# A change to a kernel

A Trainium2 kernel in raw Bass. Each change is traced through the code before it is run; then its result is given, and at the end why.

## The inputs

From the reference program:

~~~python
D_MODEL = 1024
BATCH = 1
SEQ = 512
DEPTH = 1
GRID_W = 64
CTX_LEN = 256
N_FOURIER_GROUPS = 4
FOURIER_GROUP_W = 128
FOURIER_W = N_FOURIER_GROUPS * FOURIER_GROUP_W
N_HEADS = 8
QK_NOPE = 64
QK_ROPE = 32
HEAD_QK = QK_NOPE + QK_ROPE
V_DIM = 64
Q_LORA = 256
KV_LORA = 128
MLA_W = N_HEADS * V_DIM
N_BRANCH = 2
D_FF = 4 * D_MODEL
D_IN = FOURIER_W + Q_LORA + KV_LORA + QK_ROPE + N_BRANCH * D_MODEL
ROPE_THETA = 10000.0
Q_BLOCK = 128
EPS = 1e-6
D_MIX = D_MODEL
D_CONV = D_MIX // 2
D_MLSTM = D_MIX - D_CONV
N_HEADS_2 = 4
HEAD_DIM = D_MLSTM // N_HEADS_2
CONV_WIDTH = 31
QK_CONV_WIDTH = 4
CHUNK = 128
N_GROUPS = 4
EXPERTS_PER_GROUP = 8
N_EXPERTS = N_GROUPS * EXPERTS_PER_GROUP
TOP_K = 2
D_EXPERT = D_MODEL // 2
MOE_BLOCK = 256
F_BIAS_LO = 3.0
F_BIAS_HI = 6.0
D_IN_2 = 2 * D_CONV + 4 * D_MLSTM + 2 * N_HEADS_2
_drawn_inputs = setup_inputs
def setup_inputs(seed=0):
    out = dict(first_inputs(seed))
    for name, value in second_inputs(seed + 1).items():
        if name != "x":
            out[name + "_2"] = value
    return out
def setup_inputs(seed=0):
    import zlib
    import numpy as np
    out = dict(_drawn_inputs(seed))
    spreads = {}
    factors = {'ctx': 3.928,
     'norm1_g': 4.459,
     'b_gate': 8.0,
     'q_norm_g': 8.0,
     'kv_norm_g': 8.0,
     'q_gain': 8.0,
     'k_gain': 8.0,
     'conv_b_2': 3.221,
     'conv_ln_g_2': 4.904,
     'conv_ln_b_2': 4.77,
     'qk_conv_b_2': 5.825,
     'mlstm_norm_g_2': 3.062,
     'norm_ffn_g_2': 2.908,
     'router_group_b_2': 8.0,
     'router_expert_b_2': 5.622,
     'final_norm_g_2': 2.806}
    for name, (base, spread) in spreads.items():
        noise = np.random.default_rng([zlib.crc32(name.encode()), seed]).standard_normal(out[name].shape)
        drawn = base * np.exp(spread * noise) if base else spread * noise
        out[name] = __import__('jax').numpy.asarray(drawn.astype(out[name].dtype))
    for name, factor in factors.items():
        out[name] = (out[name] * factor).astype(out[name].dtype)
    return out
~~~

## The kernel

This version passes the check below. Parts that the changes do not touch are left out, as marked.

~~~python
from contextlib import ExitStack
import concourse.bass as bass
from concourse import mybir
import numpy as np
F32 = mybir.dt.float32
FR = mybir.dt.float32r
BF = mybir.dt.bfloat16
I32 = mybir.dt.int32
U32 = mybir.dt.uint32
ALU = mybir.AluOpType
ACT = mybir.ActivationFunctionType
AX = mybir.AxisListType
P = 128
# ... lines 14 to 32 left out
def layout_constants():
    cols = {}
    n = 0
    for name, w in (("ident", 128), ("tri", 128), ("mask", 128), ("sel", 512), ("iota", 32),
# ... lines 37 to 40 left out
def constants():
    cols, n = layout_constants()
    c = np.zeros((P, n), np.float32)
    def put(name, a):
        o, w = cols[name]
        c[:a.shape[0], o:o + a.shape[1]] = a
    i = np.arange(P)
    put("ident", np.eye(P))
    put("tri", (i[:, None] < i[None, :]).astype(np.float32))
    put("mask", np.where(i[:, None] <= i[None, :], 0.0, -BIG))
# ... lines 51 to 57 stand in the diff
    ch = 2 * np.pi * ((i[:, None] * i[None, :]) % P) / P
    put("dftc", np.concatenate([np.cos(ch), np.sin(ch)], axis=1))
    put("j7", np.tile(np.arange(8), (P, 1)))
    put("pick", (i[:, None] % 32 == np.arange(2)[None, :]).astype(np.float32))
# ... lines 62 to 68 left out
    slots = np.zeros((P, 136), np.float32)
# ... lines 70 to 77 left out
    at, n = {}, 0
    for name, w in VECTORS:
        at[name] = n
        n += w
    return at, n
def unit_table():
    units, at = [], {}
    def put(key, w, k0, k1, n0, n1):
        at.setdefault(key, []).append(len(units))
        units.append((w, k0, k1, n0, n1))
    def mod(j):
        for half in range(2):
            put(("mod", j), "ada_w", 4 * half, 4 * half + 4, 512 * j, 512 * j + 512)
    def wide(key, w, k0, k1, n0, n1, step=256):
        for n in range(n0, n1, step):
            put(key, w, k0, k1, n, min(n + step, n1))
    for j, h in FIRST_ROWS:
        put(("mod", j), "ada_w", 0, 8, 512 * j + 256 * h, 512 * j + 256 * h + 256)
# ... lines 96 to 98 left out
    put("dft", "dfts", 0, 2, 0, 1024)
    wide("wf", "w_fourier", 0, 4, 0, 1024, 512)
# ... lines 101 to 140 left out
    def done(self, *key):
        if key == (None,):
            return None, 0
        if not self.real:
            return None, 0
        name, n = self.value[key]
        return self.sem(name), n
class Engine:
# ... lines 149 to 152 left out
    def inc(self, *key, on=None):
        return self.book.up(f"{self.name}_{on}" if on else self.s, 1, (self.name,) + key if key else None)
# ... lines 155 to 159 left out
    def land(self, sem, *key):
        return self.book.up("dma_" + sem, 16, ("dma",) + (key or (sem,)))
    def wait_ge(self, sem, value):
        if sem is not None and value > 0 and self.seen.get(id(sem), 0) < value:
            self.e.wait_ge(sem, value)
            self.seen[id(sem)] = value
class Bank:
    def __init__(self, i, t, before):
        self.i, self.t, self.before = i, t, before
# ... lines 169 to 173 left out
        self.at = {}
# ... lines 175 to 185 left out
        self.at[key] = b
# ... lines 187 to 191 left out
def program(nc, A, out):
    ctx = ExitStack()
    with ctx:
        build(nc, A, out, ctx)
def build(nc, A, out, ctx):
    def sb(name, shape, dt=F32):
        return ctx.enter_context(nc.sbuf_tensor(name, shape, dt))
# ... lines 199 to 211 stand in the diff
    def C(name):
        o, w = ccols[name]
        return cst[:, o:o + w]
    ident = C("ident")
    columns, width = vector_columns()
# ... lines 217 to 223 stand in the diff
    eps, warm = sb("eps", [P, 1]), sb("warm", [P, 1])
    z32 = sb("z32", [P, 32])
    rcol = sb("rcol", [P, 16])
    wifs = sb("wifs", [P, 8, 40], FR)
    wifH, wifL = wifs[:, :, 0:36], wifs[:, :, 4:40]
    z4, mp, dec, nml = sb("z4", [4, 128]), sb("mp", [4, 8]), sb("dec", [4, 4]), sb("nml", [4, 4])
    acol, wcol, dbc, ecol = (sb(n, [P, 4, 4]) for n in ("acol", "wcol", "dbc", "ecol"))
    rb = sb("rb", [P, 36])
    ovi = sb("ovi", [1, 16], I32)
    idt, gsl = sb("idt", [P, NBLK], U32), sb("gsl", [P, NBLK])
# ... lines 234 to 240 stand in the diff
    rst = at("rst", O_RST, [512])
    mod_sum = {j: (sqs, rst)[j % 2] for j in range(4, 12)}
    xT = at("xT", 0, [DK, T])
    hH, hL = at("hH", O_HH, [DK, T], FR), at("hL", O_HH + 4096, [DK, T], FR)
# ... lines 245 to 260 left out
    half_ring = [Place(O_HL + 4096 * i) for i in (2, 0, 1)]
    units = []
    FIRST_RAW = {n: O_HL + 2048 * n for n in range(6)}
# ... lines 264 to 304 left out
    for i, (name, k0, k1, n0, n1) in enumerate(table):
# ... lines 306 to 315 left out
        if i in WINOGRAD:
# ... lines 317 to 320 left out
            first = (half_ring[0].off - O_HL) // 1024 + 7 * c
# ... lines 322 to 366 left out
    hcH, hcL = at("hcH", PH + 8192, [8, 256], FR), at("hcL", PH + 10240, [8, 256], FR)
# ... lines 368 to 373 left out
    fmH, fmL = at("fmH", PH + 8192, [4, 512], FR), at("fmL", PH + 10240, [4, 512], FR)
    ga = at("ga", PH + 8192, [8, 512])
    attH, attL = at("attH", PH + 4096, [4, 512], FR), at("attL", PH + 6144, [4, 512], FR)
# ... lines 377 to 382 left out
    QH = [at("QH", o, [512], FR) for o in (PH + 15872, O_HH + 7680)] * 4
    QL = [at("QL", o, [512], FR) for o in (PH + 15360, O_HL + 11264)] * 4
    ropet = at("ropet", PH + 5632, [4, 64])
    kt, qt = at("kt", O_HL, [6, 768]), at("qt", O_HL + 4608, [4, 768])
    KH = [at("KH", O_HL + 8192 + 768 * i, [768], FR) for i in range(2)] * 4
    KL = [at("KL", O_HL + 9728 + 768 * i, [768], FR) for i in range(2)] * 4
    KH[0], KL[0] = at("KH", O_RAW, [768], FR), at("KL", O_RAW + 768, [768], FR)
    krr, Gb = at("krr", O_HL + 7680, [6, 32]), at("Gb", PH + 5888, [2, 32])
    mxs = at("mxs", PH + 16400, [2, 2, 4])
    ssk, ssq = at("ssk", O_HL + 7936, [6, 8]), at("ssq", O_HL + 7984, [4, 8])
    krss = at("krss", O_HL + 8016, [6])
    wkvb = at("wkvb", PH + 15232, [1024])
    UH, UL = at("UH", PH, [8, 512], FR), at("UL", PH + 4096, [8, 512], FR)
    TH = [at("TH", PH + 8192 + 2048 * i, [4, 256], FR) for i in range(4)]
    TL = [at("TL", PH + 9216 + 2048 * i, [4, 256], FR) for i in range(4)]
# ... lines 398 to 400 left out
    p1s, u2s, w34 = rst[:, 0:256], rst[:, 256:512], sqs.rearrange("p (i t) -> p i t", i=2)
# ... lines 402 to 409 left out
    vN, og = at("vN", PH + 12432, [4, 512]), at("og", PH + 14480, [4, 512])
    wif = at("wif", PH + 16528, [8, 8])
    sg = acc
    lsq = [scr[:, 0, :], scr[:, 1, :], at("lsq", O_HL + 8192, [512]), at("lsq", O_HL + 8704, [512])]
# ... lines 414 to 423 stand in the diff
    z = [at("z", PH + 6264 + 512 * h, [512]) for h in range(4)]
    qi = [qkc[:, h, :] for h in range(4)]
    kw = [at("kw", PH + 6264 + 512 * h, [4, 128]) for h in range(4)]
    wr = at("wr", PH + 8192, [8, 36])
    fgb = at("fgb", PH + 11264, [1024])
    gdiag, R1 = at("gdiag", PH + 12288, [8, 128]), at("R1", PH + 11264, [8, 128], FR)
# ... lines 430 to 442 left out
    O12, Ot, e8 = tmp("O12", 2, 4, 32), tmp("Ot", 8, 32, dt=FR), tmp("e8", 2, 4, 32)
    Og, Og8 = tmp("Og", 8, 64, dt=FR), e8.rearrange("p k i c -> p (k i) c")
    O8 = O12.rearrange("p k i c -> p (k i) c")
    O1, O2, e2 = O12[:, 0], O12[:, 1], e8[:, 0]
    gk, dd = sb("gk", [P, 2, 4]), tmp("dd", 4)
# ... lines 448 to 454 left out
    R1o = at("R1o", O_HL + 8192, [8, 128], FR)
# ... lines 456 to 458 left out
    xH = [at("xH", O_HH + 1024 * i, [8, 128], FR) for i in range(2)]
    xL = [at("xL", O_HH + 2048 + 1024 * i, [8, 128], FR) for i in range(2)]
    aH = [at("aH", O_HH + 4096 + 512 * i, [4, 128], FR) for i in range(2)]
    aL = [at("aL", O_HH + 5120 + 512 * i, [4, 128], FR) for i in range(2)]
# ... lines 463 to 468 left out
    Y, Ysq = at("Y", O_HL, [4, 1024]), at("Ysq", O_HL + 4096, [4, 1024])
# ... lines 470 to 473 left out
    def wx(u, m0, mw, hi, lo, n0=0, n1=T, nk=8):
        prs = []
# ... lines 476 to 482 left out
    def mm(e, o, prs, by):
        for i, (l, r) in enumerate(prs):
            ins = e.matmul(o, l, r, start=(i == 0), stop=(i == len(prs) - 1))
        ins.then_inc(*by)
# ... lines 487 to 502 left out
    def pe_program(p):
# ... lines 504 to 520 left out
        def mod_columns(i):
# ... lines 522 to 527 left out
            ins.then_inc(*p.inc("modT", "first", i))
        def mod_total(j):
# ... lines 530 to 535 left out
            ins.then_inc(*p.inc("modT", j))
# ... lines 537 to 547 left out
        def spread(s, width, freed, hold=False):
# ... lines 549 to 552 left out
            e.matmul(b.t[:, 0:width], one1[:, :], r[:, 0:width], start=True, stop=True).then_inc(*p.inc("spread", s))
# ... lines 554 to 586 left out
        def spread_half(n, h):
# ... lines 588 to 590 left out
            e.matmul(b.t[:, 0:256], one1[:, :], rst[:, hs(h)], start=True, stop=True).then_inc(*p.inc("spread", n, *part(h)))
        def last_two(name, n, hi, lo, norm):
            u = units[n]
            p.wait_ge(*done("dve", "lo", n))
            def some(m, h, k0, k1):
# ... lines 596 to 599 left out
                for k in range(k0, k1):
                    prs = tri((u.hi[:, k, m0:m0 + 128], u.lo[:, k, m0:m0 + 128]), (hi[:, k, hs(h)], lo[:, k, hs(h)]))
# ... lines 602 to 628 left out
        def by_k(name, ns, ms, hi, lo, nk, ready, freed, out_=None):
# ... lines 630 to 635 left out
            for k in range(nk):
                p.wait_ge(*done(*ready(k)))
                for b, m in zip(bs, ms):
                    u, m0 = units[ns[(m - ms[0]) // per]], (m % per) * 128
                    prs = tri((u.hi[:, k, m0:m0 + 128], u.lo[:, k, m0:m0 + 128]), (hi[:, k, :], lo[:, k, :]))
# ... lines 641 to 657 left out
        def first(k, between=None):
# ... lines 659 to 665 left out
            for b, (key, mw, u, m0, _) in zip(bs, heads_):
# ... lines 667 to 669 left out
                prs = tri((u.hi[:, k, m0:m0 + mw], u.lo[:, k, m0:m0 + mw]), (hH[:, k, :], hL[:, k, :]))
# ... lines 671 to 711 left out
        for g in range(4):
# ... lines 713 to 719 left out
            e.matmul(b.t[0:1, 128:256], fE[:, g, 1, 0:1], C("dftc")[:, 0:128], start=True, stop=True).then_inc(
# ... lines 721 to 943 left out
        for ch in range(4):
# ... lines 945 to 955 left out
            for c, n in enumerate(U_UP[ch]):
# ... lines 957 to 963 left out
                for mi in range(2):
# ... lines 965 to 967 left out
                    mm(e, b.t[:, :], wx(u, mi * 128, 128, hH, hL), p.inc("up", ch, m))
# ... lines 969 to 974 left out
        first = [(("ig",), 36, lambda k: (wifH[:, k, :], wifL[:, k, :]), ("act", "lf0"))]
        first += [(("cg", m), 128, lambda k, m=m: (u.hi[:, k, 128 * m:128 * m + 128], u.lo[:, k, 128 * m:128 * m + 128]),
                   ("act", "cg", m)) for m in range(2)]
        bs = [ps.take(key, freed) for key, _, _, freed in first]
# ... lines 979 to 982 left out
        first_by_halves([(b, key, mw, w) for b, (key, mw, w, _) in zip(bs, first)], 6)
        p.also("use", U_CG[0])
        def product(name, n, m, by):
# ... lines 986 to 989 left out
            mm(e, b.t[:, :], wx(u, (m % 2) * 128, 128, hH, hL), p.inc(name, m))
# ... lines 991 to 993 left out
            for m in range(2 if name == "cg" else 0, 2 * len(ns)):
                product(name, ns[m // 2], m, by)
        b = ps.take(("cols",), ("dve", "cols"))
        p.wait_ge(*done("dve", "negM"))
        p.wait_ge(*done("act", "em"))
        p.wait_ge(*done(*b.before))
        for c in range(4):
            sl = slice(c * 128, (c + 1) * 128)
            e.transpose(b.t[:, 4 * c:4 * c + 4], aa[:, sl], ident[0:4, 0:4])
            e.transpose(b.t[:, 16 + 4 * c:20 + 4 * c], ws[:, sl], ident[0:4, 0:4])
            e.transpose(b.t[:, 48 + 4 * c:52 + 4 * c], em[:, sl], ident[0:4, 0:4])
        for h in range(4):
            ins = e.matmul(b.t[:, 32 + 4 * h:36 + 4 * h], C("sel")[0:4, h * 128:(h + 1) * 128], dec[:, :], start=True, stop=True)
        ins.then_inc(*p.inc("cols"))
        p.stage("mlstm")
        taps = iter(range(MIXED, 31))
        def convolve(n):
            for _ in range(n):
# ... lines 1012 to 1019 left out
                if j == 30:
                    ps.drop(b)
# ... lines 1022 to 1040 stand in the diff
            for c in range(4):
                sl = slice(c * 128, (c + 1) * 128)
                ins = e.matmul(b.t[:, sl], qkc[:, 4 + h, sl], qkc[:, h, sl], start=True, stop=True)
            ins.then_inc(*p.inc("S", h))
        def keys(h):
            b = ps.take(("kT", h), ("act", "kw", h))
            p.wait_ge(*done(*b.before))
            for c in range(4):
# ... lines 1049 to 1056 stand in the diff
            p.wait_ge(*done("act", "vN", 1, 3))
            p.wait_ge(*done(*b.before))
            for c in range(3):
                e.matmul(b.t[:, c * 128:(c + 1) * 128], kw[h][:, c, :], vN[:, c, h * 128:(h + 1) * 128], start=True, stop=True)
                ins = e.matmul(b.t[:, 384 + c:510 + c], kw[h][:, c, :], one1[:, 0:126], start=True, stop=True)
            ins.then_inc(*p.inc("St", h))
        def numerator(h):
# ... lines 1064 to 1071 left out
            for c in range(4):
                sl = slice(c * 128, (c + 1) * 128)
                ins = e.matmul(b.t[:, sl], vN[:, c, h * 128:(h + 1) * 128], Wm[h][:, sl], start=True, stop=(c == 0))
# ... lines 1075 to 1077 left out
            for c in range(4):
                sl = slice(c * 128, (c + 1) * 128)
                o = bd.t[:, 4 * h + c:4 * h + c + 1]
                ins = e.matmul(o, Wm[h][:, sl], one1[:, 0:1], start=(h == 0 and c == 0), stop=False)
# ... lines 1082 to 1086 left out
        def centred(h):
# ... lines 1088 to 1090 left out
            e.matmul(b.t[:, :], C("center"), z[h], start=True, stop=True).then_inc(*p.inc("zc", h))
# ... lines 1092 to 1290 left out
        def down(x, between=None):
# ... lines 1292 to 1294 left out
            for h in range(2):
# ... lines 1296 to 1298 left out
                for q in range(2):
                    p.wait_ge(*done(*bs[q].before))
                    for k in range(2):
                        kk = 2 * h + k
                        prs = tri((aH[r][:, kk, :], aL[r][:, kk, :]),
# ... lines 1304 to 1333 left out
    def act_program(p):
# ... lines 1335 to 1353 left out
        def row(i):
            p.wait_ge(*done("pe", "use", i))
            if i > 1:
                p.wait_ge(*done("pe", "modT", "first", i - 2))
            o = 256 * (i % 2)
            e.activation(rowbuf[:, o:o + 256], ps["mod", i].t[:, 0:256], ACT.Copy).then_inc(*p.inc("row", i))
# ... lines 1360 to 1362 left out
        def root(n):
# ... lines 1364 to 1366 left out
            e.activation(rcol[:, 4 * place:4 * place + nt], ps["norm", n].t[:, 0:nt], ACT.Sqrt, bias=eps[:, :]).then_inc(
                *p.inc("rs", n))
        def square_next(n, d, src, *before):
            p.wait_ge(*done("dve", "sqa", n, d - 2) if d > 2 else done(*before))
            e.activation(scr[:, d % 2, :] if d else sqs[:, :], src, ACT.Square).then_inc(*p.inc("sq", n, d))
        def root_next(n):
            e.activation(warm[:, :], eps[:, :], ACT.Sqrt).then_inc(*p.inc("warm", n))
        def squares(n, src, d0=0, d1=8):
            width = NORMS[n][1]
            for d in range(d0, d1):
# ... lines 1377 to 1380 left out
                e.activation(scr[:, d % 2, 0:width] if d else sqs[:, 0:width], src(d), ACT.Square).then_inc(*p.inc("sq", n, d))
        def rounded(n, ds, width, shift, hi):
            for d in ds:
                p.wait_ge(*done("dve", "ns", n, d))
                if shift:
                    e.activation(hi(d), scr[:, d % 2, 0:width], ACT.Identity, bias=shift(d)).then_inc(*p.inc("nh", n, d))
                else:
                    e.activation(hi(d), scr[:, d % 2, 0:width], ACT.Copy).then_inc(*p.inc("nh", n, d))
        def copy(out_, in_, by):
            e.activation(out_, in_, ACT.Copy).then_inc(*by)
        p.stage("start")
        e.dma_start(vec[:, :], A["vec"]).then_inc(*p.land("vec"))
        e.dma_start(cst, A["cst"]).then_inc(*p.land("cst"))
# ... lines 1394 to 1407 left out
        def rounded_pair(d):
            p.wait_ge(*done("dve", "mod", "first", d + 1))
# ... lines 1410 to 1441 left out
        copy(kvraw[:, 512:768], ps["kv", 512].t[:, 0:256], p.inc("kv", 512))
        p.wait_ge(*done("pe", "kr", 512))
        copy(kr[:, 512:768], ps["kr", 512].t[0:32, 0:256], p.inc("kr", 512))
# ... lines 1445 to 1456 left out
        for g in range(4):
            p.wait_ge(*done("pe", "fb", g))
            copy(fmH[:, g, :], ps["fb", g].t[:, :], p.inc("fm", g))
        p.wait_ge(*done("pe", "use", U_DFT[0]))
        e.dma_start(wqb, A["w_qb"]).then_inc(*p.land("wq"))
        e.dma_start(ropet, A["rope"]).then_inc(*p.land("rope"))
        e.dma_start(Gb, A["gain_rows"].rearrange("p (j c) -> p j c", j=2)).then_inc(*p.land("Gb"))
        e.dma_start(wkvb, A["w_kvb"]).then_inc(*p.land("wk"))
        for half, n in enumerate(U_WF):
            use(n)
            for m in range(4 * half, 4 * half + 4):
                p.wait_ge(*done("pe", "wf", m))
                p.wait_ge(*done("dve", "np", 4, 0))
                copy(y[:, m, :], ps["wf", m].t[:, :], p.inc("y", m))
        p.stage("gates")
        def gate_of_attention(m):
            p.wait_ge(*done("pe", "g", m))
            e.activation(ga[:, m - 8, :], ps["g", m].t[:, :], ACT.Sigmoid, bias=col("b_gate", m)).then_inc(*p.inc("g", m))
        for i, n in enumerate(U_G[0:7]):
# ... lines 1476 to 1478 left out
            for m in (2 * i, 2 * i + 1):
# ... lines 1480 to 1485 left out
                else:
                    p.wait_ge(*done("dve", "yg", m - 2))
                e.activation(scr[:, m % 2, :], ps["g", m].t[:, :], ACT.Sigmoid, bias=col("b_gate", m)).then_inc(*p.inc("g", m))
# ... lines 1489 to 1495 stand in the diff
        for i in range(4):
            for q, nh in ((0, 5), (1, 3)):
# ... lines 1498 to 1506 left out
            e.activation(ssq[:, i, :], ssq[:, i, :], ACT.Sqrt, bias=eps[:, :], scale=1.0 / 96).then_inc(*p.inc("qrt", i))
        def ones(h):
            e.activation(KH[h][96:97, :], one1[96:97, 0:1].broadcast_to([1, 768]), ACT.Copy).then_inc(*p.inc("ones", h))
        p.wait_ge(*done("dve", "use", U_MOD[11][1]))
        ones(0)
        for i in range(6):
# ... lines 1513 to 1522 left out
            e.activation(ssk[:, i, :], ssk[:, i, :], ACT.Sqrt, bias=eps[:, :], scale=1.0 / 96).then_inc(*p.inc("krt", i))
# ... lines 1524 to 1571 left out
        def project_normed(name, ns, norm, before, shift):
# ... lines 1573 to 1583 left out
            def root_half(h):
                p.wait_ge(*done("pe", "sum", norm, 7, *part(h)))
                e.activation(rcol[:, 2 * h:2 * h + 2], ps[("norm", norm) + part(h)].t[:, 0:2], ACT.Sqrt, bias=eps[:, :]).then_inc(
                    *p.inc("rs", norm, *part(h)))
            def rounded_half(ds, h):
                for d in ds:
                    p.wait_ge(*done("dve", "ns", norm, d, *part(h)))
                    if shift:
                        e.activation(hH[:, d, hs(h)], scr[:, d % 2, hs(h)], ACT.Identity, bias=shift(d)).then_inc(
# ... lines 1593 to 1606 left out
        p.wait_ge(*done("pe", "modT", 11))
# ... lines 1608 to 1616 left out
        def ready(last):
            while step[0] < len(STEPS) and STEPS[step[0]][2] <= last:
# ... lines 1619 to 1628 left out
                copy(hi, block_source(n, j), p.inc("high", n, j))
# ... lines 1630 to 1637 left out
        def seven(ch, c, n):
# ... lines 1639 to 1646 left out
            copy(p1s, ps["a", ch, c].t[:, 0:256], p.inc("p1s", ch, c))
# ... lines 1648 to 1653 left out
        for ch in range(4):
            for c, n in enumerate(U_UP[ch]):
# ... lines 1656 to 1659 left out
                for m in (2 * c, 2 * c + 1):
# ... lines 1661 to 1664 left out
                    copy(UH[:, m, :], scr[:, m % 2, :], p.inc("uh", ch, m))
            if ch < 3:
                for c, n in enumerate(U_DN[ch]):
                    ready(STEP_AT[n] + 11)
                    if ch == 0 and c < 2:
                        for i in (2 * c, 2 * c + 1):
                            p.wait_ge(*done("pool", "t", i))
                            copy(TH[i], tsum[i], p.inc("th", i))
            else:
                project_normed("dn3", U_DN[3], 6, lambda m: ("dve", "ul", 3, 6 + m), None)
        convert(U_CG[1])
        p.stage("mix")
        ahead = 1
# ... lines 1678 to 1683 stand in the diff
        p.wait_ge(*done("pe", "spread", 6))
        e.activation(t0_, lf, ACT.Abs).then_inc(*p.inc("t0", 0))
        p.wait_ge(*done("act", "t0", 0))
        e.activation(t0_, t0_, ACT.Exp, scale=-1.0).then_inc(*p.inc("t0", 1))
        p.wait_ge(*done("act", "t0", 1))
        e.activation(t0_, t0_, ACT.Ln, bias=one1[0:4, 0:1]).then_inc(*p.inc("t0", 2))
        for m in range(4):
            p.wait_ge(*done("pe", "cg", m))
            e.activation(sg[:, m, :], ps["cg", m].t[:, :], ACT.Sigmoid, bias=bcol(4 + m)).then_inc(*p.inc("cg", m))
        use(U_CA[0])
        for c in range(4):
            sl = slice(c * 128, (c + 1) * 128)
            p.wait_ge(*done("dve", "negM"))
            e.activation(wi[:, sl], Mm[:, sl], ACT.Exp, bias=mp[:, c:c + 1]).then_inc(*p.inc("wi", c))
            e.activation(ws[:, sl], aa[:, sl], ACT.Exp, bias=Mm[:, c * 128 + 127:c * 128 + 128]).then_inc(*p.inc("ws", c))
# ... lines 1699 to 1704 stand in the diff
            p.wait_ge(*done("dve", "qkc", m - 2) if m > 1 else done("dve", "nl", 6, 6 + m))
            e.activation(scr[:, m % 2, :], qkc[:, m, :], ACT.Sigmoid).then_inc(*p.inc("qks", m))
        for c, n in enumerate(U_QK):
            use(n)
            for m in (2 * c, 2 * c + 1):
                p.wait_ge(*done("pe", "qk", m))
                p.wait_ge(*done("pool", "z2"))
                e.activation(qkp[:, m, 3:515], ps["qk", m].t[:, :], ACT.Identity, bias=bcol(8 + m)).then_inc(*p.inc("qk", m))
# ... lines 1713 to 1717 left out
        def value(c, i):
            p.wait_ge(*done("pe", "vN", c, i))
            copy(vN[:, i, c * 256:(c + 1) * 256], ps["vN", c, i].t[:, 0:256], p.inc("vN", c, i))
# ... lines 1721 to 1730 left out
        def gate(m):
            p.wait_ge(*done("pe", "og", m))
            e.activation(og[:, m, :], ps["og", m].t[:, :], ACT.Sigmoid, bias=bcol(20 + m)).then_inc(*p.inc("og", m))
        def centred(h):
            p.wait_ge(*done("pe", "zc", h))
            e.activation(z[h], ps["zc", h].t[:, :], ACT.Square).then_inc(*p.inc("zs", h))
            copy(Wm[h], ps["zc", h].t[:, :], p.inc("zc", h))
# ... lines 1738 to 1758 left out
        e.activation(acc[:, 3, :], ps["conv",].t[:, :], ACT.Identity, bias=col("conv_b_2", 3)).then_inc(*p.inc("conv"))
# ... lines 1760 to 1783 left out
        e.activation(rcol[:, 0:4], ps["norm", 11].t[:, :].rearrange("p (i c) -> p i c", i=4)[:, :, 0], ACT.Sqrt,
                     bias=eps[:, :]).then_inc(*p.inc("rs", 11))
        e.activation(warm[:, :], eps[:, :], ACT.Sigmoid).then_inc(*p.inc("warm", "s"))
        head(1)
        for m in range(4):
            p.wait_ge(*done("dve", "lg", m))
            p.wait_ge(*done("dve", "ls", m - 2) if m > 1 else done("pe", "sum", 11, m))
            e.activation(scr[:, m % 2, :], acc[:, m, :], ACT.Sigmoid, bias=col("conv_ln_b_2", m)).then_inc(*p.inc("lsg", m))
# ... lines 1792 to 1801 left out
        e.dma_start(wr, A["w_r"]).then_inc(*p.land("wr"))
        e.dma_start(rb[:, :], A["b_r"]).then_inc(*p.land("rb"))
        e.dma_start(slots, A["slots"]).then_inc(*p.land("slots"))
# ... lines 1805 to 1829 left out
        e.activation(rcol[:, 0:4], ps["norm", 12].t[:, :].rearrange("p (i c) -> p i c", i=4)[:, :, 0], ACT.Sqrt,
                     bias=eps[:, :], scale=0.125).then_inc(*p.inc("rs", 12))
# ... lines 1832 to 1887 left out
        for x in range(NEXP - 1):
            if x == 8:
                p.wait_ge(*done("pe", "tab", 1))
                e.dma_start(fgb, A["final_rows"]).then_inc(*p.land("fg"))
# ... lines 1892 to 1915 left out
        def rooted(i):
            e.activation(fs[:, 4 + i:5 + i], fs[:, i:i + 1], ACT.Sqrt, bias=eps[:, :], scale=1.0 / 1024).then_inc(
# ... lines 1918 to 1923 left out
    def dve_program(p):
        e = p.e
        ahead, at_ = 2, [0]
        def convert(n):
# ... lines 1928 to 1932 left out
            e.tensor_tensor(u.lo, u.raw, u.hi.bitcast(F32), ALU.subtract).then_inc(*p.inc("lo", n, on="lo"))
# ... lines 1934 to 1936 left out
        def mod(i):
            j, h = FIRST_ROWS[i]
            o = 4 * j + 2 * h
            p.wait_ge(*done("pe", "modT", "first", i))
            TT(modc[:, o:o + 2, :], ps["modT", "first", i].t[:, 0:4].rearrange("p (c q) -> p c q", c=2),
               cols("ada_b", 48)[:, o:o + 2].unsqueeze(2).broadcast_to([P, 2, 2]), ALU.add, "mod", "first", i)
        def mod_row(j):
            dst = mod_sum[j]
            if j > 5:
                p.wait_ge(*done("pe", "modT", j - 2))
# ... lines 1947 to 1961 left out
        def mod_whole(j):
            p.wait_ge(*done("pe", "modT", j))
# ... lines 1964 to 1989 left out
        def normed(n, src, gain, shift, hi, lo, before, d0=0, d1=8, between=None):
            nd, width, _, _ = NORMS[n]
            b = ps["spread", n]
            def tail(d):
                p.wait_ge(*done("act", "nh", n, d))
                if shift:
                    e.scalar_tensor_tensor(out=lo(d), in0=scr[:, d % 2, 0:width], scalar=shift(d), in1=hi(d).bitcast(F32),
                                           op0=ALU.add, op1=ALU.subtract).then_inc(*p.inc("nl", n, d))
                else:
                    e.tensor_tensor(lo(d), scr[:, d % 2, 0:width], hi(d).bitcast(F32), ALU.subtract).then_inc(
# ... lines 2000 to 2017 left out
        def copy(out_, in_, by):
            e.tensor_copy(out_, in_).then_inc(*by)
        def TT(out_, a, b, op, *key):
            e.tensor_tensor(out_, a, b, op).then_inc(*p.inc(*key))
# ... lines 2022 to 2034 left out
        def scale(d):
            p.wait_ge(*done("dve", "mod", "first", d))
# ... lines 2037 to 2154 left out
        def prepare(h):
            if h > 1:
                p.wait_ge(*done("pe", "st", h - 2, 5))
            for j0, w in ((0, 512), (4, 256)):
                sl = slice(j0 * 128, j0 * 128 + w)
                p.wait_ge(*done("act", "khh", h, j0))
                e.scalar_tensor_tensor(out=KL[h][0:96, sl], in0=ps["kh", h, j0].t[0:96, 0:w], scalar=col("k_gain")[0:96],
                                       in1=KH[h][0:96, sl].bitcast(F32), op0=ALU.mult, op1=ALU.subtract).then_inc(
                    *p.inc("kl", h, j0))
            p.wait_ge(*done("act", "qhh", h))
            e.scalar_tensor_tensor(out=QL[h][0:96, :], in0=ps["qh", h].t[0:96, :], scalar=col("q_gain")[0:96],
                                   in1=QH[h][0:96, :].bitcast(F32), op0=ALU.mult, op1=ALU.subtract).then_inc(*p.inc("ql", h))
# ... lines 2167 to 2231 left out
        def last_two(name, n, scale, before, norm, gain, shift):
# ... lines 2233 to 2261 left out
            def lower_half(d, h):
                p.wait_ge(*done("act", "nh", norm, d, *part(h)))
                if shift:
                    e.scalar_tensor_tensor(out=hL[:, d, hs(h)], in0=scr[:, d % 2, hs(h)], scalar=shift(d),
                                           in1=hH[:, d, hs(h)].bitcast(F32), op0=ALU.add, op1=ALU.subtract).then_inc(
                        *p.inc("nl", norm, d, *part(h)))
                else:
                    e.tensor_tensor(hL[:, d, hs(h)], scr[:, d % 2, hs(h)], hH[:, d, hs(h)].bitcast(F32), ALU.subtract).then_inc(
# ... lines 2270 to 2297 left out
        def project(name, ns, scale, before, norm=None, gain=None, shift=None, coming=None, behind=None):
# ... lines 2299 to 2340 left out
        def lower_pair(ch, c):
            p.wait_ge(*done("act", "us", ch, c))
            e.tensor_tensor(UL[:, 2 * c:2 * c + 2, :], scr[:, :, :], UH[:, 2 * c:2 * c + 2, :].bitcast(F32),
                            ALU.subtract).then_inc(*p.inc("ul", ch, 2 * c))
# ... lines 2345 to 2368 left out
        def lower_sum(i):
            p.wait_ge(*done("act", "th", i))
            TT(TL[i], tsum[i], TH[i].bitcast(F32), ALU.subtract, "tl", i)
# ... lines 2372 to 2391 left out
        e.scalar_tensor_tensor(out=lf, in0=lf, scalar=0.0, in1=t0_, op0=ALU.min, op1=ALU.subtract).then_inc(*p.inc("lf"))
# ... lines 2393 to 2398 left out
        TT(aa, ig, bc, ALU.subtract, "aa")
        for c in range(4):
# ... lines 2401 to 2403 left out
            e.tensor_tensor_scan(Mm[:, sl], aa[:, sl], aa[:, sl], mp[:, c:c + 1], ALU.max, ALU.max).then_inc(*p.inc("Ms", c))
            p.wait_ge(*done("dve", "Ms", c))
            TT(mp[:, c + 1:c + 2], bc[:, l:l + 1], Mm[:, l:l + 1], ALU.add, "mp", c)
        p.wait_ge(*done("dve", "mp", 3))
        TT(em, bc, Mm, ALU.add, "em")
        p.wait_ge(*done("dve", "em"))
        TS(Mm, Mm, -1.0, None, ALU.mult, key=("negM",))
        taps = iter([(m, j) for m in range(4) for j in range(31 if m < 3 else MIXED)])
        def convolve(n):
            for _ in range(n):
# ... lines 2414 to 2417 left out
                    e.tensor_scalar(acc[:, m, :], up[:, m, 0:512], wc, col("conv_b_2", m), ALU.mult, ALU.add).then_inc(
                        *p.inc("conv", m, j))
                else:
# ... lines 2421 to 2426 stand in the diff
            for m in (2 * c, 2 * c + 1):
                p.wait_ge(*done("pe", "ca", m))
                p.wait_ge(*done("act", "cg", 3))
                p.wait_ge(*done("pool", "z1"))
# ... lines 2431 to 2436 stand in the diff
                                   in1=scr[:, m % 2, :], op0=ALU.mult, op1=ALU.mult).then_inc(*p.inc("qkc", m))
        for c, n in enumerate(U_QK):
            use(n)
# ... lines 2440 to 2457 left out
        copy(acol[:, :, :], b.t[:, 0:16].rearrange("p (c h) -> p c h", c=4), p.inc())
        copy(wcol[:, :, :], b.t[:, 16:32].rearrange("p (c h) -> p c h", c=4), p.inc())
        copy(ecol[:, :, :].rearrange("p h c -> p c h"), b.t[:, 48:64].rearrange("p (c h) -> p c h", c=4), p.inc())
        copy(dbc[:, :, :], b.t[:, 32:48].rearrange("p (h c) -> p h c", h=4), p.inc("cols"))
        def weights(h):
            p.wait_ge(*done("dve", "cols"))
            p.wait_ge(*done("pe", "nm", h))
            for c in range(4):
                sl = slice(c * 128, (c + 1) * 128)
                ins = e.scalar_tensor_tensor(out=Wm[h][:, sl], in0=ps["nm", h].t[:, sl], scalar=acol[:, c, h:h + 1],
                                             in1=C("mask"), op0=ALU.add, op1=ALU.add)
            ins.then_inc(*p.inc("wm", h))
        def queries(h):
# ... lines 2471 to 2473 left out
            p.wait_ge(*done("pe", "wi", h))
            TT(qi[h], qkc[:, h, :], ps["wi", h].t[:, :], ALU.mult, "qi", h)
        def states(h):
            b = ps["St", h]
            p.wait_ge(*done("pe", "St", h))
            copy(St[h][:, 0, :], b.t[:, 0:128], p.inc())
            copy(nst[:, h, 0:1], b.t[:, 384:385], p.inc("St", h, 1))
# ... lines 2481 to 2710 left out
        def lower_a(x):
            r = x % 2
            p.wait_ge(*done("act", "aH", x))
            TT(aL[r], ps["ea", x].t[:, :].rearrange("p (d c) -> p d c", d=4), aH[r].bitcast(F32), ALU.subtract, "aL", x)
# ... lines 2715 to 2747 left out
    def pool_program(p):
# ... lines 2749 to 2751 left out
        for t, v in ((oneD, 1.0 / 1024), (oneQ, 1.0 / 256), (oneK, 1.0 / 128), (one1, 1.0), (one5, 1.0 / 512), (eps, EPS)):
            ins = e.memset(t[:, :], v)
        ins.then_inc(*p.inc("one"))
        e.memset(z32[:, :], 0.0).then_inc(*p.inc("z32"))
# ... lines 2756 to 2761 stand in the diff
            e.tensor_tensor(heads(kt[:, i, :], 8)[:, :, 64:96], krr[:, i:i + 1, :].broadcast_to([P, 8, 32]),
                            ssk[:, i, :].unsqueeze(2).broadcast_to([P, 8, 32]), ALU.mult).then_inc(*p.inc("kr", i))
        def q_scale(i):
# ... lines 2765 to 2794 left out
        sub(f1, f1, h11[0], ALU.subtract, "t1")
        sub(f1, f1, h11[1], ALU.subtract, "t", 0)
        sub(f2, h22[0], f1, ALU.subtract, "t2")
        sub(f2, f2, h22[1], ALU.add, "t", 1)
        p.wait_ge(*done("dve", "tl", 0))
        sub(f1, f2, h11[0], ALU.subtract, "t3")
        sub(f1, f1, h11[1], ALU.subtract, "t", 2)
        p.wait_ge(*done("dve", "tl", 1))
        sub(f2, h21[0], f2, ALU.subtract, "t4")
# ... lines 2804 to 2806 left out
        for n in WINOGRAD:
# ... lines 2808 to 2810 left out
            for name, out_, a, b, op in (("s1", S1, a21, a22, ALU.add), ("s2", S2, S1, a11, ALU.subtract),
                                         ("s3", S3, a11, a21, ALU.subtract), ("s4", S4, a12, S2, ALU.subtract)):
                if last:
                    p.wait_ge(*done(*block_low(last, BLOCKS.index(name))))
                sub(out_, a, b, op, name, n)
# ... lines 2816 to 2821 stand in the diff
        for j in range(MIXED, 31):
            if j > MIXED + 1:
                p.wait_ge(*done("pe", "conv", j - 2))
# ... lines 2825 to 2827 left out
        e.tensor_copy(triB, C("tri")).then_inc(*p.inc("tri"))
        e.tensor_copy(oneB, one1[:, :]).then_inc(*p.inc("bf"))
        p.stage("moe")
        def gather(x):
# ... lines 2832 to 2841 left out
            e.indirect_dma_start(out=xg[r], out_offset=None, in_=hd_[:, :],
                                 in_offset=bass.IndirectOffsetOnAxis(ap=idt[:, x:x + 1], axis=0), bounds_check=T - 1,
                                 oob_is_err=False).then_inc(*p.land("xg%d" % r, "xg", x))
        for x in range(4):
            gather(x)
        for x in range(NEXP - 2):
# ... lines 2848 to 2855 left out
            e.indirect_dma_start(out=od[:, :], out_offset=bass.IndirectOffsetOnAxis(ap=idt[:, x:x + 1], axis=0),
                                 in_=yb[x % 3], in_offset=None, bounds_check=T - 1, oob_is_err=False,
                                 compute_op=ALU.add).then_inc(*p.land("yb%d" % (x % 3), "yb", x))
        for x in range(NEXP - 2, NEXP):
            for q in range(2):
# ... lines 2861 to 2864 left out
                e.indirect_dma_start(out=od.rearrange("t (q d) -> (t q) d", q=2),
# ... lines 2866 to 2868 left out
                    *p.land("yb%d_%d" % (x % 3, q), "yb", x, q))
# ... lines 2870 to 2872 left out
    def sp_program(p):
        e = p.e
        p.stage("start")
        def load(n):
# ... lines 2877 to 2883 left out
            if n == U_E["g", 1][1]:
                for i in range(4):
                    p.wait_ge(*done("act", "hN", i, 0))
                    e.dma_start(hd_[i * 128:(i + 1) * 128, 0:768], hN[:, i, 0:768]).then_inc(*p.land("hd0", "hd", 0, i))
# ... lines 2888 to 2897 left out
            if n == U_OUT[0]:
                p.wait_ge(*done("pe", "modT", 11))
# ... lines 2900 to 2903 left out
            e.dma_start(u.flat, u.view).then_inc(*p.land("raw%d" % u.place, "u", n))
        e.dma_start(xT, A["x"]).then_inc(*p.land("x"))
        for n in (0, 8, 1, 9, 2, 3, 4, 5, 6, 7):
            load(n)
        e.dma_start(ctxT, A["ctx"]).then_inc(*p.land("c"))
# ... lines 2909 to 2915 left out
        for i in range(4):
            p.wait_ge(*done("dve", "res", i))
            e.dma_start(out[0, i * 128:(i + 1) * 128, :], Y[:, i, :]).then_inc(*p.land("out", "out", i))
        p.wait_ge(*done("dma", "out", 3))
        e.nop()
    def brought_back(p):
# ... lines 2922 to 2932 left out
        for i in range(4):
            e.dma_start(Y[:, i, :], od[i * 128:(i + 1) * 128, :]).then_inc(*p.land("ga%d" % i, "ga", i))
# ... lines 2935 to 2952 left out
    def o_sp(e, j):
        if j:
            e.wait_ge(so["pe"], NPE * j)
        else:
            e.dma_start(slots, A["slots"]).then_inc(so["sl"], 16)
# ... lines 2958 to 2960 left out
        e.dma_start(dst, A["experts"][bass.ds(v, 1)].rearrange("a s p n -> p (a s) n")).then_inc(so["ld"], 16)
# ... lines 2962 to 3190 left out
~~~

## The check

Each version is built for the chip and then run in the instruction-level simulator with its race detector on. The run must end, and the outputs must be finite and agree with the reference within bounds. A version can fail by a data race, a semaphore race, a deadlock, NaN or inf, wrong values, a read of memory that it has not written, or a refusal by the build. The simulator fills memory that was never written with NaN and refuses most reads of bytes that still belong to an earlier tile.

## Change 1, to the kernel above

~~~diff
--- before.py
+++ after.py
@@ -51,7 +51,9 @@
     sel = np.zeros((4, 4, 128))
     for h in range(4):
         sel[h, h, :] = 1
-    put("sel", sel.reshape(4, 512))
+    twice = np.zeros((36, 512))
+    twice[0:4] = twice[32:36] = sel.reshape(4, 512)
+    put("sel", twice)
     put("center", np.eye(P) - 1.0 / P)
     put("iota", np.tile(np.arange(32), (P, 1)))
     put("rev", np.tile(64 - np.arange(32), (P, 1)))
@@ -199,13 +201,14 @@
     book = Book(lambda name: ctx.enter_context(nc.semaphore(name)))
     done = book.done
     base0 = (nc.sbuf_base + 31) // 32 * 32
-    NAR = 50416
+    NAR = 50416 + 1024
     slab = ctx.enter_context(nc.sbuf_tensor("slab", [P, NAR], F32))
     made = {}
     def at(name, off, shape, dt=F32):
         made[name] = made.get(name, 0) + 1
         t = nc.alloc_sbuf_tensor_at(f"{name}{made[name]}", [P] + list(shape), dt, offset=base0 + 4 * off, align_bytes=4)
         return t[tuple(slice(None) for _ in range(len(shape) + 1))]
+    O_SQS, O_ROW = 50416, 50928
     O_HH, O_CST, O_SCR, O_RST, O_RAW, O_HL, PH = 4112, 12352, 13712, 14736, 15248, 21392, 33680
     ccols, cw = layout_constants()
     cst = at("cst", O_CST, [cw])
@@ -217,7 +220,7 @@
     vec = sb("vec", [P, width])
     modc = sb("modc", [P, 48, 2])
     sil = sb("sil", [P, 16])
-    rowbuf = sb("rowbuf", [P, 512])
+    rowbuf = at("rowbuf", O_ROW, [512])
     A1, A2 = sb("A1", [P, 8, 2]), sb("A2", [P, 8])
     oneD, oneQ = sb("oneD", [P, 4]), sb("oneQ", [P, 4])
     oneK, one1, one5 = sb("oneK", [P, 128]), sb("one1", [P, 128]), sb("one5", [P, 128])
@@ -234,7 +237,7 @@
     idh = sb("idh", [P, 4], U32)
     keep = sb("keep", [P, 48])
     fs = sb("fs", [P, 8])
-    sqs = sb("sqs", [P, 512])
+    sqs = at("sqs", O_SQS, [512])
     nst = sb("nst", [P, 4, 4])
     dmax, vsum = sb("dmax", [P, 16]), sb("vsum", [P, 16])
     scr = at("scr", O_SCR, [2, 512])
@@ -414,10 +417,12 @@
     MIXED = 20
     COMING = (4, 5, 0, 1, 2, 3, 6, 7)
     diag = [C("dftc")[:, 0:128], C("dftc")[:, 128:256]]
-    brow = rowbuf[0:1, :]
+    biasF, Mf, wf = (at("rowsF", o, [512], FR) for o in (O_ROW, O_SQS, O_RST))
+    selF = at("selF", O_CST + ccols["sel"][0], [512], FR)
     g5 = at("g5", O_HL + 8192, [5, 512])
     aa, bc, Mm, wi, ws = (g5[0:4, i, :] for i in range(5))
     ig, lf, em = aa, Mm, bc
+    bias_hi = at("bias_hi", O_HL + 8192, [512], FR)[32:33]
     t0_ = rst[0:4, :]
     St = [at("St", O_HL + 10752 + 384 * h, [3, 128]) for h in range(4)]
     Wm = [at("Wm", PH + 4216 + 512 * h, [512]) for h in range(4)]
@@ -1022,19 +1027,21 @@
         def value(c, i):
             u = units[U_V[c]]
             b = ps.take(("vN", c, i), ("act", "vN", c, i))
-            p.wait_ge(*done("dma", "br"))
+            p.wait_ge(*done("dve", "bias"))
+            p.wait_ge(*done("act", "bias", 1))
             p.wait_ge(*done("dve", "lo", U_V[c]))
             p.wait_ge(*done(*b.before))
             prs = []
             for k in range(8):
                 prs += tri((hH[:, k, i * 128:(i + 1) * 128], hL[:, k, i * 128:(i + 1) * 128]), (u.hi[:, k, :], u.lo[:, k, :]))
-            mm(e, b.t[:, 0:256], prs + [(one1[0:1, :], brow[0:1, c * 256:(c + 1) * 256])], p.inc("vN", c, i))
+            mm(e, b.t[:, 0:256], prs + [(selF[0:33, 0:128], biasF[0:33, c * 256:(c + 1) * 256])], p.inc("vN", c, i))
             if i == 3:
                 p.also("use", U_V[c])
         def weights(h):
             b = ps.take(("nm", h), ("dve", "wm", h))
+            p.wait_ge(*done("dve", "Mf"))
             p.wait_ge(*done(*b.before))
-            e.matmul(b.t[:, :], C("sel")[0:4, h * 128:(h + 1) * 128], Mm, start=True, stop=True).then_inc(*p.inc("nm", h))
+            e.matmul(b.t[:, :], selF[0:36, h * 128:(h + 1) * 128], Mf[0:36, :], start=True, stop=True).then_inc(*p.inc("nm", h))
             b = ps.take(("S", h), ("dve", "S", h))
             p.wait_ge(*done("dve", "qkc", 4 + h))
             p.wait_ge(*done(*b.before))
@@ -1049,8 +1056,9 @@
                 ins = e.transpose(b.t[:, c * 128:(c + 1) * 128], qkc[:, 4 + h, c * 128:(c + 1) * 128], ident)
             ins.then_inc(*p.inc("kT", h))
             b = ps.take(("wi", h), ("dve", "qi", h))
+            p.wait_ge(*done("dve", "wf"))
             p.wait_ge(*done(*b.before))
-            e.matmul(b.t[:, :], C("sel")[0:4, h * 128:(h + 1) * 128], wi, start=True, stop=True).then_inc(*p.inc("wi", h))
+            e.matmul(b.t[:, :], selF[0:36, h * 128:(h + 1) * 128], wf[0:36, :], start=True, stop=True).then_inc(*p.inc("wi", h))
         def states(h):
             b = ps.take(("St", h), ("dve", "St", h, 3))
             p.wait_ge(*done("act", "kw", h))
@@ -1489,7 +1497,9 @@
         p.stage("att")
         e.dma_start(wif, A["w_if"]).then_inc(*p.land("wif"))
         p.wait_ge(*done("pe", "modT", "first", 7))
-        e.dma_start(brow, A["b_v"]).then_inc(*p.land("br"))
+        e.dma_start(rowbuf[32:33, :], A["b_v"]).then_inc(*p.land("br", "br", 0))
+        p.wait_ge(*done("pool", "zb"))
+        e.dma_start(rowbuf[0:1, :], A["b_v"]).then_inc(*p.land("br", "br", 1))
         p.wait_ge(*done("pe", "krt"))
         p.wait_ge(*done("dve", "yg", 6))
         e.activation(scr[:, 0, 0:192], ps["krt",].t[:, 0:192], ACT.Square).then_inc(*p.inc("krsq"))
@@ -1678,6 +1688,7 @@
         use(U_CG[1])
         b = ps["ig",]
         p.wait_ge(*done("pe", "ig"))
+        p.wait_ge(*done("pool", "z5"))
         e.activation(ig, b.t[0:4, :], ACT.Identity, bias=col("b_i")[0:4]).then_inc(*p.inc("ig"))
         e.activation(lf, b.t[32:36, :], ACT.Identity, bias=col("b_f")[0:4]).then_inc(*p.inc("lf0"))
         p.wait_ge(*done("act", "lf0"))
@@ -1699,6 +1710,13 @@
             e.activation(dec[:, c:c + 1], mp[:, c:c + 1], ACT.Exp, bias=Mm[:, c * 128 + 127:c * 128 + 128]).then_inc(
                 *p.inc("dec", c))
         e.activation(em, em, ACT.Exp, scale=-1.0).then_inc(*p.inc("em"))
+        copy(selF[0:36, :], C("sel")[0:36, :], p.inc("sel"))
+        copy(Mf[0:32, :], g5[0:32, 2, :], p.inc("Mf"))
+        p.wait_ge(*done("act", "wi", 3))
+        copy(wf[0:32, :], g5[0:32, 3, :], p.inc("wf"))
+        p.wait_ge(*done("dma", "br", 1))
+        copy(bias_hi, rowbuf[32:33, :], p.inc("bias", 0))
+        copy(biasF[0:32, :], rowbuf[0:32, :], p.inc("bias", 1))
         use(U_CA[1])
         def gated(m):
             p.wait_ge(*done("dve", "cv", m))
@@ -2421,6 +2439,13 @@
                     p.wait_ge(*(done("dve", "conv", m, j - 1) if j else done("act", "conv")))
                     e.scalar_tensor_tensor(out=acc[:, m, :], in0=up[:, m, j:j + 512], scalar=wc, in1=acc[:, m, :],
                                            op0=ALU.mult, op1=ALU.add).then_inc(*p.inc("conv", m, j))
+        def stack_rows():
+            p.wait_ge(*done("act", "Mf"))
+            TT(Mf[32:36, :], Mm, Mf[0:4, :].bitcast(F32), ALU.subtract, "Mf")
+            p.wait_ge(*done("act", "wf"))
+            TT(wf[32:36, :], wi, wf[0:4, :].bitcast(F32), ALU.subtract, "wf")
+            p.wait_ge(*done("act", "bias", 1))
+            TT(biasF[32:33, :], rowbuf[32:33, :], bias_hi.bitcast(F32), ALU.subtract, "bias")
         for c, n in enumerate(U_CA):
             use(n)
             convolve(c)
@@ -2431,6 +2456,7 @@
                 e.scalar_tensor_tensor(out=up[:, m, 30:542], in0=ps["ca", m].t[:, :], scalar=bcol(m), in1=sg[:, m, :],
                                        op0=ALU.add, op1=ALU.mult).then_inc(*p.inc("ca", m))
                 convolve(1 if m % 2 else 6)
+        stack_rows()
         def gated(m):
             p.wait_ge(*done("act", "qks", m))
             e.scalar_tensor_tensor(out=qkc[:, m, :], in0=qkc[:, m, :], scalar=1.0 if m < 4 else float(128) ** -0.5,
@@ -2756,6 +2782,8 @@
         e.memset(z4[:, :], 0.0)
         e.memset(mp[:, :], 0.0).then_inc(*p.inc("z4"))
         p.stage("att")
+        p.wait_ge(*done("pe", "modT", "first", 7))
+        e.memset(rowbuf[0:32, :], 0.0).then_inc(*p.inc("zb"))
         def k_scale(i):
             p.wait_ge(*done("dve", "krc", i))
             p.wait_ge(*done("dve", "krr", 2))
@@ -2816,6 +2844,7 @@
             last = n
         p.stage("mix")
         p.wait_ge(*done("pe", "mlp"))
+        e.memset(g5[0:32, 2:4, :], 0.0).then_inc(*p.inc("z5"))
         e.memset(up[:, :, 0:30], 0.0).then_inc(*p.inc("z1"))
         e.memset(qkp[:, :, 0:3], 0.0).then_inc(*p.inc("z2"))
         p.wait_ge(*done("pe", "mlp"))
~~~

### Trace

1. The hunks, in order.
- `sel` gets a second copy in rows 32:36; still 512 columns.
- `NAR` grows by 1024; `O_SQS, O_ROW = 50416, 50928`.
- `rowbuf` and `sqs` move from `sb` into the slab.
- New FR views `biasF` (on `rowbuf`), `Mf` (on `sqs`), `wf` (on `rst`), `selF` (on `cst` "sel"), `bias_hi` (partition 32 of `g5` row 0); `brow` goes.
- PE `value`, `weights`, `keys`: FR operands of 33 or 36 partitions, new waits; the wait on `dma br` goes.
- ACT "att": two DMAs on semaphore `dma_br`, wait on pool `zb`.
- ACT "mix": wait on pool `z5`; five copies.
- DVE `stack_rows`: three subtractions, called after the `U_CA` loop.
- Pool: memsets `zb` and `z5`.

2. Space and offsets. The slab gains 1024 words, and two `sb` tiles of 512 words leave: 4096 − 2·2048 = 0 bytes. `sqs` spans 50416..50928 and `rowbuf` 50928..51440 = `NAR`. `selF` sits at 12352 + 384 = 12736, up to 13248, below `O_SCR` 13712. `O_RST` 14736 + 512 = 15248 = `O_RAW`. Everything fits.

3. The two DMAs on `dma_br`. The first lands at 16 and the second at 32. The only wait is `done("dma", "br", 1)` = 32, which both must complete to reach. The Trainium skill, "DMA: Bandwidth & Descriptors", warns about a wait at an intermediate count with two DMAs in flight; nobody waits at 16. The destinations are partition 32 and partition 0, disjoint. The partition-0 DMA follows `p.wait_ge(*done("pool", "zb"))`, so it lands after the memset of `rowbuf[0:32]`. The partition-32 DMA and the memset both follow `done("pe", "modT", "first", 7)`, the wait that guarded the old write into `rowbuf`.

4. Could `zb` or `z5` deadlock? `zb` needs only PE `modT first 7` and pool's start stage. `z5` follows `done("pe", "mlp")`; ACT waits for it just after `done("pe", "ig")`, and `ig` is in PE's mix stage, behind the MLP products. Neither wait closes a cycle. `z5` covers `g5[0:32, 2:4]`, and ACT's `lf` write (row 2) and `wi` write (row 3) come after the wait. DVE's write of `lf` takes `t0_`, which ACT makes later still.

5. `copy(Mf[0:32, :], g5[0:32, 2, :])`. Partitions 0:4 are `Mm`, last written by DVE `negM`; ACT waited `done("dve", "negM")` in the loop above. Partitions 4:32 are zeros from `z5`. The destination is `sqs`, last used for norm 6; `ig` needs the normed `hH`, so those reads are upstream of `done("pe", "ig")`. Later users of `sqs` are in lines left out.

6. `copy(wf[0:32, :], ...)` writes over `rst`, which holds `t0_`. The last reader is DVE `lf`, upstream of `negM`. ACT had waited `done("pe", "spread", 6)`, the PE read of `rst`. The source `wi` chunks 0..3 are covered by `done("act", "wi", 3)`, the fourth of the four `wi` counts on ACT's semaphore.

7. `copy(selF[0:36, :], C("sel")[0:36, :], p.inc("sel"))` rewrites the bytes of `cst` columns 384..896 in place. Who else reads those bytes? PE still does, unchanged:
`ins = e.matmul(b.t[:, 32 + 4 * h:36 + 4 * h], C("sel")[0:4, h * 128:(h + 1) * 128], dec[:, :], ...)` for h = 0..3, columns 0..128 up to 384..512 of `sel`, partitions 0:4, all inside the copy's destination.

8. Is that read ordered with the copy? PE's waits before it are `done("dve", "negM")`, `done("act", "em")` and `done(*b.before)`. The copy is the ACT instruction directly after `em`, so with `em` at count n the copy is n + 1; waiting for n says nothing of it. `negM` precedes the copy as well. `b.before` is the key that freed the bank's previous tenant. The banks taken before include `ig`, `cg` 0..3 and the products of the loop above; `lf0` and ACT `cg` keys all precede `em`.

9. Can a later key carry the order? ACT runs `use(U_CA[1])` after the five copies. If PE's products for `U_CA[1]` wait on `done("dve", "lo", n)` of a unit whose high part ACT converts after the copies, the order would follow, and `cols` comes after the product loop on PE. With `ahead = 1`, ACT's `use(U_CA[0])`, before the copies, converts `U_CA[1]`; `use(U_CA[1])`, after them, converts the next unit. The names the product loop covers (lines 991 to 993) and the bodies of `use` are left out.

10. What the printed lines give for that loop. It is generic over `name, ns` with a special case for "cg". PE's other functions in "mlstm" cover, among others, `vN`, `nm`, `S`, `kT`, `wi`, `St`; `ca`, `qk` and `og` are made through `product`. DVE copies `cols` after its `U_QK` loop, and on PE `cols` comes after the product loop. ACT's `gated` and `qk` evacuation follow the copies, so a `qk` unit converted after them would order PE's `cols` behind the copy. This corrects the weight of step 8: the race stays possible, but the printed order points to a chain that closes it. The opposite direction needs nothing if the copy comes first.

11. New readers of `selF`. `value` waits `done("act", "bias", 1)`, four counts past `sel`. `weights` waits DVE `Mf`, which waited ACT `Mf`, one count past `sel`.

12. `stack_rows`, first line: `TT(Mf[32:36, :], Mm, Mf[0:4, :].bitcast(F32), ...)`. Both inputs start at partition 0, the output at 32. The Trainium skill, "VectorE: DVE Perf Modes", has the compiler compare the start partitions of the SBUF inputs, and its hold rule treats a changed output quadrant as a case that runs. The third line has both inputs at partition 32, which explains `bias_hi`. It overwrites `rowbuf[32:33]` in place, after `done("act", "bias", 1)`, which counts past `bias 0`, the other reader. `bias_hi` lies at partition 32 of `g5`, outside `aa` (0:4) and `z5` (0:32). PE's `value` reads of the result wait on `done("dve", "bias")`.

13. Values and shapes. `selF[0:36, h]` has ones at rows h and 32 + h, giving high plus low of `Mm` and `wi`; rows 4:32 are zero times zero. `selF[0:33, 0:128]` has ones at rows 0 and 32, giving `biasF[0]` + `biasF[32]` = high + low of `b_v`; rows 1:32 were zeroed by `zb`. Contraction sizes match at 33 and 36, M = 128, N = 256 or 512, within a bank. All 36 and 33 rows are written under the FR names before the reads. On FR operands with fewer than 128 rows the Trainium skill does not say; `KH[h][0:96]` and row 96 show FR operands of partial height in this kernel.

14. Weighing. No fault is certain on the printed lines. The riskiest new access is the in-place `selF` copy against the `cols` matmuls, whose waits on `negM` and `em` stop short of it; it is closed through the product loop ahead of `cols`, per step 10. Next is reuse of `sqs` and `rst` while they hold `Mf` and `wf`, in unseen lines. A data race ranks first among failures, a refusal by the build second. The forecast is a pass, by a modest margin.

Verdict before the run: it passes the check (chance of passing: 57 in 100).

### Result

The version read memory that it had not written, or went out of bounds.

~~~text
RuntimeError: Attempt to read data for sbuf tensor cst1_49 (id: 7) accessed memory that's potentially conflicting with
  - selF1_1078 (line 209, 
~~~

## Trying a fix

The message refuses a read made under the name `cst1_49` because its bytes conflict with `selF1_1078`; it is cut after "line 209, ", which belongs to `selF`. `copy(selF[0:36, :], C("sel")[0:36, :], p.inc("sel"))` writes 512 words of `cst` from O_CST + 384 under that second name. Step 7 names a later reader: the `cols` matmuls still take `C("sel")[0:4, ...]`. Step 10 takes the copy-first order as harmless, but in that order the bytes belong to `selF`, so the old name is refused. Waits on `negM` and `em` do not count the copy either. The repair needs a read under `selF`, after ACT `sel`. `dec` is F32, so the operand needs a bitcast to F32; zeros and ones are unchanged. `weights` and `keys` already read `selF`; this is the only other printed PE reader.

~~~diff
--- before.py
+++ after.py
@@ -1009,5 +1009,6 @@
             e.transpose(b.t[:, 48 + 4 * c:52 + 4 * c], em[:, sl], ident[0:4, 0:4])
         for h in range(4):
-            ins = e.matmul(b.t[:, 32 + 4 * h:36 + 4 * h], C("sel")[0:4, h * 128:(h + 1) * 128], dec[:, :], start=True, stop=True)
+            p.wait_ge(*done("act", "sel"))
+            ins = e.matmul(b.t[:, 32 + 4 * h:36 + 4 * h], selF[0:4, h * 128:(h + 1) * 128].bitcast(F32), dec[:, :], start=True, stop=True)
         ins.then_inc(*p.inc("cols"))
         p.stage("mlstm")
~~~

The matmuls read the bytes under the name that wrote them. `sel` directly follows `em` on ACT and needs nothing from `cols`, so no cycle arises. Space and values stay as they were. The remaining risks are a reader of `C("sel")` in left-out lines, and the other shared bytes: `bias_hi` beside `aa`, `biasF` over `rowbuf`, and reuse of `sqs` or `rst`. A pass is somewhat more likely than not. Chance of passing: 66 in 100.

The patched version passed the check.

The run confirms that a read under `selF`, placed after `done("act", "sel")`, cures the fault for the check; on a chip the patched version was not run. The other uses of `sqs`, `rst`, `rowbuf` and `g5` raised no refusal either. The whole change is kept. The renamed read and the wait were run only together, so neither is proven necessary alone. For the result the patch only quiets the check: the matmuls read the same bytes, which hold the same zeros and ones before and after the copy. The try called the `cols` matmuls the only printed PE reader besides `weights` and `keys`; `value` reads these bytes too, already under `selF` and after `done("act", "bias", 1)`.

## Why change 1 failed

The case turns on the name of a read, and the rule comes from the check: bytes written through a second tensor may in most cases no longer be read through the first, however well the two are ordered, unless they have been written again through the first. Before the change only the DMA into `cst` had written the `sel` columns, so the `cols` matmuls read bytes that still belonged to `cst`. The copy writes zeros and ones over the same zeros and ones.

On a chip. Only the checker objects to this; by the code and the pages no harm to the result on a chip follows (not run).

The trace in hindsight. Step 7 found both lines, the copy and the `cols` matmuls. Steps 8 to 10 then asked only "Is that read ordered with the copy?". Step 10 ended: "The opposite direction needs nothing if the copy comes first." That assumed, unchecked, that order is enough. With the copy first, the read is refused; with no order, the pair is a race for the check. Neither branch led to a pass.

Step 13 checked names only for the new FR reads, not for old-name reads left behind. Step 14's "No fault is certain on the printed lines" is therefore false, and its ranking of a data race first and a build refusal second left out the refused read.

Step 10's chain also rested on lines left out. The possible race of step 8 is closed in the patched version by `done(*b.before)`. The offsets in step 2 and the counts in step 11 hold.

To carry over. When a change adds a second tensor over existing bytes and writes through it, list every remaining read under the old name: the simulator refuses most such reads after the write, however well they are ordered, unless the bytes have been written again under the old name. A read moved to the new name also needs an order after that write.
